# A change to a kernel

A Trainium2 kernel in Tile. Each change is traced through the code before it is run; then its result is given, and at the end why.

## The inputs

From the reference program:

~~~python
D_MODEL = 1024
BATCH = 1
SEQ = 1024
DEPTH = 2
PE_DIM = 256
EPS = 1e-6
NEG = -1e30
F32 = jnp.float32
CHUNK = 128
RET_HEADS = 4
RET_DK = 128
RET_DV = 256
ML_HEADS = 4
ML_DK = 128
ML_DV = 256
ML_CONV = 4
ML_F_BIAS_LO = 3.0
ML_F_BIAS_HI = 6.0
AB_SIZES = (RET_HEADS * RET_DK, RET_HEADS * RET_DK, RET_HEADS * RET_DV, RET_HEADS * RET_DV,
            ML_HEADS * ML_DK, ML_HEADS * ML_DK, ML_HEADS * ML_DV, ML_HEADS, ML_HEADS,
            ML_HEADS * ML_DV, ML_HEADS * ML_DV)
AB_IN = sum(AB_SIZES)
AB_MIX = RET_HEADS * RET_DV + ML_HEADS * ML_DV
NSA_HEADS = 16
NSA_GROUPS = 4
NSA_HPG = NSA_HEADS // NSA_GROUPS
NSA_DH = 64
CMP_STRIDE = 16
CMP_LEN = 2 * CMP_STRIDE
CMP_HIDDEN = 128
SEL_BLOCK = 64
SEL_TOPN = 4
WINDOW = 512
Q_BLOCK = 64
NSA_W = NSA_HEADS * NSA_DH
NSA_KV = NSA_GROUPS * NSA_DH
S5_GROUPS = 32
S5_GROUP_CH = 16
S5_STATE = 64
S5_WIDTH = S5_GROUPS * S5_GROUP_CH
CD_IN = sum(CD_SIZES)
CD_MIX = NSA_W + S5_WIDTH
~~~

## The kernel

This version passes the check below. Parts that the changes do not touch are left out, as marked.

~~~python
from contextlib import ExitStack
import numpy as np
import concourse.bass as bass
import concourse.tile as tile
from concourse import mybir
import concourse._compat as _compat
def _quiet(msg, *args, **kwargs):
    pass
_compat.warn_once_per_call_stack = _quiet
_compat.log.warn_once_per_call_stack = _quiet
FT = mybir.dt.float32
FR = mybir.dt.float32r
AF = mybir.ActivationFunctionType
OP = mybir.AluOpType
AX = mybir.AxisListType
PSUM = bass.MemoryType.PSUM
DRAM = bass.MemoryType.DRAM
S = 1024
D = 1024
NT = 8
# ... lines 21 to 45 left out
    tt = 128 * np.arange(8)[None, :, None] + q[:, :, None]
# ... lines 47 to 78 left out
def body(tc, A, out, dbg=None):
# ... lines 80 to 82 left out
    def pool(name, bufs=1, **k):
        return ctx.enter_context(tc.tile_pool(name=name, bufs=bufs, **k))
    cst = pool("cst")
    dram = pool("dram", space=DRAM)
    wraw = pool("wraw", 2)
    wsp = pool("wsp", 6)
    sm = pool("sm", 4)
    px_ = ExitStack()
    psA = px_.enter_context(tc.tile_pool(name="psA", bufs=3, space=PSUM))
    psB = px_.enter_context(tc.tile_pool(name="psB", bufs=5, space=PSUM))
# ... lines 93 to 98 left out
    def const_load(p, name, bufs=1):
# ... lines 100 to 103 left out
    ident = C("ident")
# ... lines 105 to 108 left out
    def row_ap(ap, n, p=128):
        return bass.AP(tensor=ap.tensor, offset=ap.offset, ap=[[0, p], [1, n]])
    def mm(o, l, r, start, stop, **k):
        return t.matmul(o, l, r, start=start, stop=stop, **k)
    last_load, pre = [None], {}
    def load_w(w, segs, kt0, nk=2, gain=None, wp=None):
        n = sum(b for _, b in segs)
        wp = wp or wsp
        gain = gain or pre.get(id(w))
        tiles = [pl.tile([128, 2, 512], dt, name=nm, tag=nm) for pl, dt, nm in ((wraw, FT, "raw"), (wp, FR, "whi"), (wp, FR, "wlo"))]
        if nk > 2:
            tiles = [x.rearrange("p a (b n) -> p (a b) n", n=1024 // nk) for x in tiles]
        raw, hi, lo = (x[:, :nk, :n] for x in tiles)
        o = 0
        for c0, b in segs:
            last_load[0] = nc.sync.dma_start(raw[:, :, o:o + b],
                              w[kt0 * 128:(kt0 + nk) * 128, c0:c0 + b].rearrange("(k p) c -> p k c", p=128))
# ... lines 126 to 132 stand in the diff
                v.scalar_tensor_tensor(lo[:, k], raw[:, k], gain(kt0 + k), hi[:, k].bitcast(FT),
                                       op0=OP.mult, op1=OP.subtract)
        return hi, lo
    def chunk(w, segs, nkt=8, kt0=0, gain=None, pack=True):
        if pack and sum(b for _, b in segs) <= 256:
            x = [load_w(w, segs, kt0 + 4 * k, 4, gain) for k in range(nkt // 4)]
            return [tuple(y[:, 2 * j:2 * j + 2] for y in c) for c in x for j in range(2)]
        return [load_w(w, segs, kt0 + 2 * k, 2, gain) for k in range(nkt // 2)]
    def proj_tok(ps, uT, i, ck, n, c0=0, nkt=8, start=True, stop=True):
        uh, ul = uT
        for k in range(nkt):
            wh, wl = ck[k // 2]
            wh, wl = wh[:, k % 2, c0:c0 + n], wl[:, k % 2, c0:c0 + n]
# ... lines 146 to 149 left out
    def proj_col(ps, uT, half, ck, c0, m=128, nkt=8):
        uh, ul = uT
        for k in range(nkt):
            wh, wl = ck[k // 2]
            wh, wl = wh[:, k % 2, c0:c0 + m], wl[:, k % 2, c0:c0 + m]
            a, b = uh(k, half=half), ul(k, half=half)
            mm(ps, wh, a, k == 0, False)
            mm(ps, wh, b, False, False)
            mm(ps, wl, a, False, k == nkt - 1)
    def act_tiles(p, name):
        hi, lo = zip(*([p.tile([128, 8, 512], FR, name=f"{name}{a}{i}") for a in "hl"] for i in range(2)))
# ... lines 161 to 167 left out
    def transpose_split(x, i, hi, lo, nk=8, off=None):
        for k4 in range(0, nk, 4):
# ... lines 170 to 173 left out
            ps3 = ps[:, :n4 * 128].rearrange("p (k n) -> p k n", k=n4)
# ... lines 175 to 180 left out
        v.tensor_scalar(a, ms, scale, EPS, op0=OP.mult, op1=OP.add)
# ... lines 182 to 186 left out
    yD = dram.tile([S, D], FT, name="yD")
    s5D = dram.tile([128, 32, 704], FT, name="s5D")
    h5D = dram.tile([16, 32, 256], FT, name="h5D")
    qD = dram.tile([128, 16, S], FT, name="qD")
    kD = dram.tile([4, 2, 128, S], FT, name="kD")
    vD = dram.tile([S, 8, 2, 64], FT, name="vD")
    akD = dram.tile([NA, S], FT, name="akD")
    acD = dram.tile([NA, 64], FT, name="acD")
# ... lines 195 to 201 stand in the diff
    xin = A["x"][0]
    ph1 = ExitStack()
    ph2 = ExitStack()
    p1 = ph1.enter_context(tc.tile_pool(name="p1", bufs=1, side="right", reuse_waits="tile"))
    p2 = ph2.enter_context(tc.tile_pool(name="p2", bufs=2, reuse_waits="tile"))
    uT, uhi, ulo = act_tiles(p1, "u")
    W1 = A["cd_w_in"][0]
# ... lines 209 to 211 left out
    ps = psB.tile([128, 512], FT, name="gnp", tag="psB")
# ... lines 213 to 227 left out
    def s5_prepare(e):
# ... lines 229 to 232 left out
        def tt(o, a, b, op):
            v.tensor_tensor(o, a, b, op=op)
        sml = p.tile([128, 10, 32], FT, name="sml", tag="o2")
        ar, ai, ld, x, th, l2, a1, cr, ci, tq = (sml[:, k, :] for k in range(10))
        an = p.tile([32, 2, 2, 64], FT, name="an", tag="MX", bufs=2)
        for k, src in enumerate((A["s5_a_re"][0], A["s5_a_im"][0])):
# ... lines 239 to 242 left out
        ps = psB.tile([128, 512], FT, name="anp", tag="psB")
# ... lines 244 to 248 left out
        tt(x, ar, ld, OP.mult)
        tt(th, ai, ld, OP.mult)
        shp = [128, 32, 9]
        ml = p.tile(shp, FT, name="ml", tag="wt")
        tn = p.tile(shp, FT, name="tn", tag="tmp5")
        pr = p.tile(shp, FT, name="pr")
# ... lines 255 to 262 stand in the diff
            v.tensor_scalar(q, q, 12582912.0, -12582912.0, op0=OP.add, op1=OP.add)
            v.scalar_tensor_tensor(dst, q, -C1, tn, op0=OP.mult, op1=OP.add)
            v.scalar_tensor_tensor(dst, q, -C2, dst, op0=OP.mult, op1=OP.add)
            if add:
                v.tensor_scalar(dst, dst, add, None, op0=OP.add)
            v.tensor_scalar(dst, dst, 3.1415925, -3.1415925, op0=OP.min, op1=OP.max)
# ... lines 269 to 278 stand in the diff
        def rotate(oc, os, xc, xs, yc, ys, tmp):
            tt(oc, xc, yc, OP.mult)
            tt(tmp, xs, ys, OP.mult)
            tt(oc, oc, tmp, OP.subtract)
            tt(os, xs, yc, OP.mult)
            tt(tmp, xc, ys, OP.mult)
# ... lines 285 to 295 left out
        v.tensor_copy(rough[:, :, :, 1], fine[:, :, :, 7])
        for n in (1, 2, 4, 8):
            double(rough, 1, min(n, 15 - n), n)
        yield
        tt(l2, ar, ar, OP.mult)
# ... lines 301 to 312 stand in the diff
        B, JB = p.tile([128, 32, 16], FT, name="B5"), p.tile([128, 32, 16], FT, name="JB")
        bre, bim = (A[n][0].rearrange("g p c -> p g c") for n in ("s5_b_re", "s5_b_im"))
        nc.sync.dma_start(B[0:64], bre)
# ... lines 316 to 319 left out
        bb, jb = p.tile([128, 32, 16], FT, name="bb"), p.tile([128, 32, 16], FT, name="jb")
# ... lines 321 to 329 left out
        cc, jc = B, JB
        cre, cim = (A[n][0].rearrange("g c p -> (g c) p") for n in ("s5_c_re", "s5_c_im"))
        for m in range(4):
            for k, dst in enumerate((cc, jc)):
                cn = p.tile([128, 128], FT, name="cn", tag="MX", bufs=2)
                rows = slice(m * 128, (m + 1) * 128)
                nc.sync.dma_start(cn[:, 0:64], (cre, cim)[k][rows, :])
                nc.sync.dma_start(cn[:, 64:128], (cim, cre)[k][rows, :])
                ps = psB.tile([128, 512], FT, name="ctp", tag="psB")
                t.transpose(ps[:, :128], cn, ident)
                d = dst[:, m * 8:(m + 1) * 8, :]
                sv = ps[:, :128].rearrange("p (g c) -> p g c", g=8)
                v.tensor_scalar(d[0:64], sv[0:64], -1.0 if k else 1.0, None, op0=OP.mult)
                v.tensor_scalar(d[64:128], sv[64:128], -1.0, None, op0=OP.mult)
# ... lines 344 to 351 stand in the diff
            tmp = p.tile([128, 2, 9, 16], FT, name="tmp5", tag="tmp5")
            def power(o, n, l0, x1, p1, x2, p2, op):
                sh = [128, 2, n, 16]
                a = lambda z: z[:, gs, None, :].to_broadcast(sh)
                w = lambda z: z[:, gs, l0:l0 + n][:, :, :, None].to_broadcast(sh)
                tt(o, a(x1), w(p1), OP.mult)
# ... lines 358 to 372 stand in the diff
            nc.gpsimd.dma_start(s5D[:, gs, 192:448], MO.rearrange("p q a n -> p q (a n)"))
            yield
            MC = p.tile([128, 2, 2, 128], FT, name="MC", tag="MX", bufs=2)
            sh = [128, 2, 16, 8]
            u4 = lambda z: z.rearrange("p q (a b) -> p q a b", a=16)
            rg = lambda z: rough[:, z, gs, :, None].to_broadcast(sh)
# ... lines 379 to 384 left out
            ps = psB.tile([128, 512], FT, name="vtp", tag="psB")
            for k in range(2):
                t.transpose(ps[:, k * 128:(k + 1) * 128], vt[:, k, :, :], ident)
            p4 = ps[:, :256].rearrange("p (q n) -> p q n", q=2)
            s.activation(MA[:, :, 0:128], p4, AF.Copy)
            s.activation(MA[:, :, 128:192], p4[:, :, 0:64], AF.Copy)
# ... lines 391 to 399 stand in the diff
        nc.sync.dma_start(x, bass.AP(tensor=A["consts"].tensor, offset=A["consts"][0, DC0 + h * 128].offset,
                                  ap=[[A["consts"].shape[1], 128], [512, 2], [1, 128]]))
        return x
    gL = [float((1.0 - 2.0 ** (-5.0 - h)) ** 128) for h in range(4)]
    def halve(hi, lo, src, eng=v):
        s.activation(hi, src, AF.Copy)
        eng.tensor_tensor(lo, src, hi.bitcast(FT), op=OP.subtract)
    def parts(name, shape, bufs=2):
# ... lines 408 to 413 left out
        s.activation(dst, z_ps, AF.Tanh, scale=0.5)
        v.scalar_tensor_tensor(dst, dst, 1.0, z_ps, op0=OP.add, op1=OP.mult)
    def values_in(ck, n, extra=None):
# ... lines 417 to 425 left out
            ps = psA.tile([128, 512], FT, name="pj", tag="psA")
# ... lines 427 to 431 left out
    def cell(c, scf, q, kz, vc, st, n, decay):
        sc = parts("s", [128, 128])
        halve(*sc, scf)
        yp = psB.tile([128, 512], FT, name="yp", tag="psB")
# ... lines 436 to 438 left out
        if c < NT - 1:
# ... lines 440 to 442 left out
            if st is None:
                s.activation(ns[:, :n], kp[:, :n], AF.Copy)
            else:
                v.scalar_tensor_tensor(ns[:, :n], st[:, :n], decay, kp[:, :n], op0=OP.mult, op1=OP.add)
            st = ns
        return yp, st
    def y_tile():
        return p2.tile([128, 4, 256], FT, name="y", tag="y")
    PZ = 2
    def retention_head(h):
        kcols, vcols = [(h * 128, 128), (512 + h * 128, 128)], [(1024 + h * 256, 256), (2048 + h * 256, 256)]
        Z = []
        def z_in(i, ps):
            if i % 4 == 0:
                Z.append(p2.tile([128, 4, 256], FT, name="z", tag="z"))
            gate_z(ps, Z[-1][:, i % 4, :])
            if h or i > PZ:
                next(prep, None)
            if h == 0 and i > 4:
                next(prep, None)
        if h == 0:
            X = {i: load_x(i) for i in range(2)}
            norm_in(0, X[0][0])
            with tc.issue_after(X[1][1].ins):
                cV = chunk(W0, vcols)
            X.update({i: load_x(i) for i in (2, 3)})
            vals = values_in(cV, 512, z_in)
            for i in range(NT):
# ... lines 471 to 481 left out
        for half in range(2):
            for m in range(2):
                ps = psA.tile([128, 512], FT, name="pj", tag="psA")
# ... lines 485 to 564 left out
        gl = sm.tile([4, 8], FT, name="gl", tag="gl", bufs=1)
# ... lines 566 to 601 left out
        ps = psB.tile([128, 512], FT, name="spp", tag="psB")
# ... lines 603 to 626 left out
                ps = psA.tile([128, 512], FT, name="pj", tag="psA")
# ... lines 628 to 642 left out
        st, Y = None, []
# ... lines 644 to 687 left out
            ps = psA.tile([128, 512], FT, name="pj", tag="psA")
            proj_tok(ps, uT, i, cO, 512)
            th = p2.tile([128, 256], FT, name="th", tag="z")
# ... lines 691 to 702 left out
            th = p2.tile([128, 256], FT, name="th", tag="z")
# ... lines 704 to 708 left out
    prep = s5_prepare(e3)
# ... lines 710 to 713 left out
        rows_ = p2.tile([64, 128], FT, name="rows", tag="sh")
# ... lines 715 to 719 left out
        ps = psB.tile([128, 512], FT, name="colp", tag="psB")
# ... lines 721 to 727 left out
    for _ in prep:
# ... lines 729 to 748 left out
        def next(self):
            self.n += 1
            return self.p[self.pat[(self.n - 1) % len(self.pat)]]
# ... lines 752 to 754 left out
    def local(hi, lo):
        return (lambda k, i=None: hi[:, k, :]), (lambda k, i=None: lo[:, k, :])
    def in_pairs(front, proj, after=None, order=tuple(range(NT))):
        T = {0: front(order[0]), 1: front(order[1])}
# ... lines 759 to 771 left out
    def split_tile(pw, x, nk=8, bufs=3):
        x2 = pw.tile([128, 2, 8, 128], FR, name="mhl", tag="thl", bufs=bufs)
        hi, lo = x2[:, 0], x2[:, 1]
        transpose_split(x, 0, hi, lo, nk)
        return hi, lo
    def out_stage(pw, src, w, kt0, ext, gain, sink, nkt=8, after=None):
        wq = square_weights(w, ext, gain, kt0, nkt)
# ... lines 779 to 797 left out
    def gate_stage(pw, layer, ext, src, dst, nxt=None, ppD=None, order=tuple(range(NT)), ph=None, late=()):
        wq = square_weights(A["pe_gate"][layer], ext)
# ... lines 800 to 806 left out
        def front(i):
# ... lines 808 to 814 left out
            X = h1, split_tile(pw, h1, bufs=3 if nxt else 4)
            if ppD is None:
                pt = pw.tile([128, 512], FT, name="pt", tag="th2", bufs=2)[:, :256]
# ... lines 818 to 821 left out
                pTs[i] = pT = pw.tile([128, 2, 2, 128], FR, name="pT", tag="pT", bufs=2)
# ... lines 823 to 838 left out
            ps = psA.tile([128, 512], FT, name="gp", tag="psA")
# ... lines 840 to 847 left out
        us, pTs = {}, {}
        def turn(i):
            if i > 0:
                transpose_split(us.pop(i - 1), 0, nxt[0][(i - 1) // 4], nxt[1][(i - 1) // 4], off=((i - 1) % 4) * 128)
            if i < NT:
                h1 = us[i]
                u = us[i] = pw.tile([128, D], FT, name="u1", tag="u1", bufs=1)
                ms = sm.tile([128, 1], FT, name="ms", tag="ms")
                s.activation(u, h1, AF.Square, accum_out=ms)
                r = rstd_of(ms, 1, 1.0 / D, "rs")
                v.tensor_scalar(u, h1, r, None, op0=OP.mult)
# ... lines 859 to 884 left out
        hs = slice(hf * 512, (hf + 1) * 512)
# ... lines 886 to 903 left out
    uT = (acc1(vh), acc1(vl))
    halves = [[x[:, :, hf * 512:(hf + 1) * 512] for hf in range(2)] for x in (vh, vl)]
    with ExitStack() as e:
        pw = e.enter_context(tc.tile_pool(name="pw", bufs=1, reuse_waits="tile"))
# ... lines 908 to 910 left out
    if dbg is not None and dbg["stop"] == "l0":
        nc.sync.dma_start(dbg["o"], hD[1])
# ... lines 913 to 915 left out
        return
    with tc.issue_after(last_load[0].ins):
# ... lines 918 to 937 stand in the diff
        for c in range(2):
            ck = chunk(W1, [(512 * c, 512)])
            for half in range(2):
                for m in range(4):
                    ps = pz[0][0].tile([128, 512], FT, name="pj", tag=pz[0][1])
                    proj_col(ps, uT, half, ck, m * 128)
                    qs = pd[0].tile([128, 2, 512], FR, name="qst", tag="st")
                    for b in range(2):
                        src = ps[b * 64:(b + 1) * 64, :]
# ... lines 947 to 952 left out
        ck = chunk(W1, [(1536 + 64 * (m // 2) if m % 2 == 0 else 2048 + 64 * (m // 2), 64) for m in range(8)])
        for gg in range(4):
            for half in range(2):
                ps = pz[0][0].tile([128, 512], FT, name="pj", tag=pz[0][1])
# ... lines 957 to 962 left out
        ck = chunk(W1, [(1792, 256), (2304, 256)])
        for i in range(NT):
            ps = pz[0][0].tile([128, 512], FT, name="pj", tag=pz[0][1])
# ... lines 966 to 976 left out
                ps = pz[0][0].tile([128, 512], FT, name="pj", tag=pz[0][1])
                proj_tok(ps[:, :n], uT, i, ck, n)
                zt = pd[0].tile([128, 2, 512], FT, name="zt", tag="st").rearrange("p a n -> p (a n)")
# ... lines 980 to 987 left out
    def group(gg):
        K = {}
        for b in (1, 0):
            kh = wsp.tile([128, 2, 512], FR, name="kh", tag="whi").rearrange("p a b -> p (a b)")
            kl = wsp.tile([128, 2, 512], FR, name="kl", tag="wlo").rearrange("p a b -> p (a b)")
            vt = wsp.tile([128, 2, 512], FR, name="vt", tag=("whi", "wlo")[b]).rearrange("p a (i d) -> p (a i) d", d=128)
            rows = slice(64 * b, 64 * b + 64)
# ... lines 995 to 999 left out
            K[b] = kh, kl, vt
        return K
    with ExitStack() as e:
        ed = ExitStack()
        pd = [ed.enter_context(tc.tile_pool(name="pd", bufs=3, reuse_waits="tile"))]
        e5 = ExitStack()
# ... lines 1006 to 1038 stand in the diff
                qs = slice(q * 128, (q + 1) * 128)
                mm(s1[:, qs], M[:, q, 0:128], U[:, q, :], True, True)
                mm(s2[:, qs], M[:, q, 64:192], U[:, q, :], True, True)
            cosT, sinT = M[:, :, 576:704], M[:, :, 704:832]
            t1 = pb.tile([128, 2, 128], FT, name="t1", tag="t1", bufs=1)
            t2 = pb.tile([128, 2, 128], FT, name="t2", tag="t2", bufs=1)
# ... lines 1045 to 1047 left out
            for q in range(2):
                gq = b * 2 + q
                v.tensor_tensor_scan(t1[:, q, :], rho[:, gq:gq + 1].to_broadcast([128, 128]), t1[:, q, :], 0.0,
                                     op0=OP.mult, op1=OP.add)
            co = pb.tile([128, 2, 128], FT, name="co", tag="co")
            so = pb.tile([128, 2, 128], FT, name="so", tag="so")
            g.memset(co[:, :, 0:1], 0.0)
            g.memset(so[:, :, 0:1], 0.0)
            v.tensor_tensor(co[:, :, 1:], t1[:, :, :127], cosT[:, :, :127], op=OP.mult)
            v.tensor_tensor(so[:, :, 1:], t1[:, :, :127], sinT[:, :, :127], op=OP.mult)
            core[b] = M, U, co, so
        def core_out(b):
            M, U, co, so = core.pop(b)
# ... lines 1061 to 1074 stand in the diff
                next(gen)
            if b > 0:
                core_out(b - 1)
# ... lines 1078 to 1092 stand in the diff
        n1 = ctx.enter_context(tc.tile_pool(name="n1", bufs=1, reuse_waits="tile"))
        nq = ctx.enter_context(tc.tile_pool(name="nq", bufs=3, reuse_waits="tile"))
        pd[0] = e.enter_context(tc.tile_pool(name="pd2", bufs=3, side="right", reuse_waits="tile"))
# ... lines 1096 to 1107 left out
        for kv in range(2):
            ck = chunk(W1, [(1024 + 256 * kv, 256)])
# ... lines 1110 to 1113 left out
                    ps = psA.tile([128, 512], FT, name="pj", tag="psA")
# ... lines 1115 to 1163 left out
        for _ in range(9):
# ... lines 1165 to 1167 left out
        nh = ctx.enter_context(tc.tile_pool(name="nh", bufs=2, reuse_waits="tile"))
        ep = ExitStack()
        pC = ep.enter_context(tc.tile_pool(name="pC", bufs=1, space=PSUM, reuse_waits="tile"))
# ... lines 1171 to 1177 stand in the diff
            q3 = nq.tile([128, 4, 128], FR, name="q3", tag="q3", bufs=3)
# ... lines 1179 to 1185 stand in the diff
            for h in range(4):
                mm(ps[:, h * 64:h * 64 + w], q2[:, h, :], kcH[:, gg, :w], True, False)
                mm(ps[:, h * 64:h * 64 + w], q3[:KA, h, :], kcL[:KA, gg, :w], False, True)
            sc = nh.tile([128, 4, 64], FT, name="scc", tag="scc")
            m4 = nh.tile([128, 4], FT, name="m4", tag="m4")
# ... lines 1191 to 1231 left out
            ps = pC.tile([128, 512], FT, name="co", tag="pc")
# ... lines 1233 to 1238 left out
        for n, _ in enumerate(gen):
# ... lines 1240 to 1245 left out
    W2 = A["cd_w_out"][0]
    ext1 = Ext(dict(x=xf), "xxwxwwxw")
    with ExitStack() as e:
        np_ = e.enter_context(tc.tile_pool(name="np", bufs=2, reuse_waits="tile"))
        n2 = e.enter_context(tc.tile_pool(name="n2", bufs=2, reuse_waits="tile"))
        pT = e.enter_context(tc.tile_pool(name="pT", bufs=3, space=PSUM, reuse_waits="tile"))
        pV = e.enter_context(tc.tile_pool(name="pV", bufs=1, space=PSUM, reuse_waits="tile"))
        pF = e.enter_context(tc.tile_pool(name="pF", bufs=1, space=PSUM, reuse_waits="tile"))
        pf = e.enter_context(tc.tile_pool(name="pf", bufs=1, side="right", reuse_waits="tile"))
        nc.scalar.dma_start(gts, gD)
        def split(dst_shape, ps, tag, bufs):
            hi = n2.tile([128, 512], FR, name=tag + "h", tag=tag + "h", bufs=bufs)
            lo = n2.tile([128, 512], FR, name=tag + "l", tag=tag + "l", bufs=bufs)
# ... lines 1259 to 1261 left out
        def scores(K, q2, q3, i, b, mask0, sums):
            nk = 128 * (i + 1) if b == 0 else 128 * min(i + 1, 5)
            k0 = 128 * (i + 1) - nk
            mask = mask0 if b == 0 else wmask[:, 640 - nk:]
            cuts = [(0, nk)] if nk <= 512 else [(0, nk // 2), (nk // 2, nk)]
            P = []
            for h in range(4):
                pr = np_.tile([128, (S, 640)[b]], FT, name="pr", tag=f"pr{b}", bufs=(5, 4)[b])
                nm = nh.tile([128, 2], FT, name="nm", tag="nm", bufs=8)
                for c, (x, y) in enumerate(cuts):
                    ps = pS.tile([128, 512], FT, name="sc", tag="sc")
                    mm(ps[:, :y - x], q2[:, h, :], K[0][:, k0 + x:k0 + y], True, False)
                    pace[0] = mm(ps[:, :y - x], q3[:KA, h, :], K[1][:KA, k0 + x:k0 + y], False, True)
                    v.tensor_tensor_reduce(pr[:, x:y], ps[:, :y - x], mask[:, x:y], op0=OP.add, op1=OP.min, scale=-1.0,
                                           scalar=nm[:, 0:1] if c else 3e38, accum_out=nm[:, c:c + 1])
                c = len(cuts) - 1
                s.activation(pr[:, :nk], pr[:, :nk], AF.Exp, scale=-1.0, bias=nm[:, c:c + 1],
# ... lines 1279 to 1285 stand in the diff
                ps = pT.tile([128, 512], FT, name="pt", tag="pt")
                for h in range(4):
                    t.transpose(ps[:, h * 128:(h + 1) * 128], P[h][:, k * 128:(k + 1) * 128], ident)
                hi, lo = split(128, ps, "pth", 3)
# ... lines 1290 to 1314 stand in the diff
                return ps
# ... lines 1316 to 1357 stand in the diff
                while (3, i) not in ready:
                    yield
                rows = slice(i * 128, (i + 1) * 128)
                hv = [slice(hf * 512, (hf + 1) * 512) for hf in range(2)]
# ... lines 1362 to 1365 left out
                T = turn(x, 2)
                yield
                ms = sm.tile([128, 2], FT, name="ms2", tag="ms2")
                for hf in range(2):
                    v.tensor_tensor(y[hf], y[hf], product(T, wq[hf], 2), op=OP.add)
                    s.activation(ftile(), y[hf], AF.Square, accum_out=ms[:, hf:hf + 1])
                    yield
                v.tensor_tensor(ms[:, 0:1], ms[:, 0:1], ms[:, 1:2], op=OP.add)
                r = rstd_of(ms[:, 0:1], 1, 1.0 / D, "rs")
                for hf in range(2):
# ... lines 1376 to 1389 stand in the diff
            while credit[0] > 0.99:
                credit[0] -= 1
                with tc.issue_after(pace[0].ins), tc.high_priority(offset=FOFF):
                    next(fill, None)
        FOFF = -1000
        for n, (gg, i) in enumerate(units):
            rows = slice(i * 128, (i + 1) * 128)
            cols = slice(256 * gg, 256 * gg + 256)
            zt = n2.tile([128, 256], FT, name="zn", tag="zn", bufs=3)
            nc.sync.dma_start(zt, zD[rows, cols])
            if n % 8 == 2 and gg < 3:
                KV[gg + 1] = group(gg + 1)
            if n + 1 < len(units) and n + 1 not in hs_:
                hs_[n + 1] = head(*units[n + 1])
# ... lines 1404 to 1430 stand in the diff
        for _ in fill:
            pass
# ... lines 1433 to 1439 stand in the diff
    qx_ = ExitStack()
    psB = qx_.enter_context(tc.tile_pool(name="psB2", bufs=5, space=PSUM, reuse_waits="tile"))
    psA = qx_.enter_context(tc.tile_pool(name="psA2", bufs=3, space=PSUM, reuse_waits="tile"))
    with ExitStack() as e:
        pw = e.enter_context(tc.tile_pool(name="pw4", bufs=1, reuse_waits="tile"))
        def late_tile(i, y):
            rows = slice(i * 128, (i + 1) * 128)
# ... lines 1447 to 1450 left out
            gp = pw.tile([128, D], FT, name="lg", tag="lg")
            nc.sync.dma_start(gp, row_ap(A["norm_post"][1], D))
            T = split_tile(pw, x, 2, bufs=4)
            for hf in range(2):
                hs = slice(hf * 512, (hf + 1) * 512)
# ... lines 1456 to 1478 left out
def kernel(**inputs):
# ... lines 1480 to 1483 left out
    arrays, A = {}, {}
    fixed = {"consts": CONST, "augq": AUGQ}
    for name, shape in list(_INS.items()) + [(k, c.shape) for k, c in fixed.items()]:
        a = fixed[name] if name in fixed else np.ascontiguousarray(inputs[name])
        assert tuple(a.shape) == tuple(shape)
# ... lines 1489 to 1495 stand in the diff
~~~

## The check

Each version is built for the chip and then run in the instruction-level simulator with its race detector on. The run must end, and the outputs must be finite and agree with the reference within bounds. A version can fail by a data race, a semaphore race, a deadlock, NaN or inf, wrong values, a read of memory that it has not written, or a refusal by the build. The simulator fills memory that was never written with NaN and refuses most reads of bytes that still belong to an earlier tile. Tile gives a tile its slot at its first write; tiles of one tag take their slots in the order in which the code first writes them, while other ready work may be reordered; a deadlock over slots is found when the kernel is built.

## Change 1, to the kernel above

~~~diff
--- before.py
+++ after.py
@@ -126,7 +126,7 @@
             o += b
         if gain is None:
             s.activation(hi, raw, AF.Copy)
-            v.tensor_tensor(lo, raw, hi.bitcast(FT), op=OP.subtract)
+            (v if wp is wsp else g).tensor_tensor(lo, raw, hi.bitcast(FT), op=OP.subtract)
         else:
             for k in range(nk):
                 s.activation(hi[:, k], raw[:, k], AF.Copy, scale=gain(kt0 + k))
@@ -195,7 +195,7 @@
     aqD = dram.tile([NA, 16, S], FT, name="aqD")
     zD = dram.tile([S, S], FT, name="zD")
     mixN = dram.tile([S, S], FT, name="mixN")
-    mixS = dram.tile([128, 8, 512], FT, name="mixS")
+    mixS = dram.tile([512, 8, 128], FT, name="mixS")
     rho = cst.tile([128, 32], FT, name="rho")
     hD = [dram.tile([S, D], FT, name=f"hD{i}") for i in range(3)]
     W0 = A["ab_w_in"][0]
@@ -255,8 +255,8 @@
         pi = p.tile(shp, FT, name="pi")
         q = p.tile(shp, FT, name="q5", tag="vt")
         for l in range(9):
-            v.tensor_scalar(ml[:, :, l], x, float(l), None, op0=OP.mult)
-            v.tensor_scalar(tn[:, :, l], th, float(l), None, op0=OP.mult)
+            v.tensor_scalar(ml[:, :, l], x, float(8 - l), None, op0=OP.mult)
+            v.tensor_scalar(tn[:, :, l], th, float(8 - l), None, op0=OP.mult)
         s.activation(ml, ml, AF.Exp)
         for dst, turn, add in ((pi, 0.0, 0.0), (pr, 0.25, float(np.pi / 2))):
             v.tensor_scalar(q, tn, float(1.0 / PI2), turn, op0=OP.mult, op1=OP.add)
@@ -269,10 +269,10 @@
             s.activation(dst, dst, AF.Sin)
         fine = p.tile([128, 2, 32, 8], FT, name="fine")
         rough = p2.tile([128, 1024], FT, name="rough", tag="oo", bufs=1).rearrange("p (a g n) -> p a g n", a=2, g=32)
-        v.tensor_copy(fine[:, 0, :, 0], pr[:, :, 8])
-        v.tensor_copy(fine[0:64, 1, :, 0], pi[0:64, :, 8])
-        v.tensor_scalar(fine[64:128, 1, :, 0], pi[64:128, :, 8], -1.0, None, op0=OP.mult)
-        v.tensor_copy(rho, ml[:, :, 8])
+        v.tensor_copy(fine[:, 0, :, 0], pr[:, :, 0])
+        v.tensor_copy(fine[0:64, 1, :, 0], pi[0:64, :, 0])
+        v.tensor_scalar(fine[64:128, 1, :, 0], pi[64:128, :, 0], -1.0, None, op0=OP.mult)
+        v.tensor_copy(rho, ml[:, :, 0])
         tt(pr, pr, ml, OP.mult)
         tt(pi, pi, ml, OP.mult)
         yield
@@ -301,12 +301,12 @@
         tt(tq, ai, ai, OP.mult)
         tt(l2, l2, tq, OP.add)
         v.reciprocal(l2, l2)
-        v.tensor_scalar(a1, pr[:, :, 1], -1.0, None, op0=OP.add)
+        v.tensor_scalar(a1, pr[:, :, 7], -1.0, None, op0=OP.add)
         tt(cr, a1, ar, OP.mult)
-        tt(tq, pi[:, :, 1], ai, OP.mult)
+        tt(tq, pi[:, :, 7], ai, OP.mult)
         tt(cr, cr, tq, OP.add)
         tt(cr, cr, l2, OP.mult)
-        tt(ci, pi[:, :, 1], ar, OP.mult)
+        tt(ci, pi[:, :, 7], ar, OP.mult)
         tt(tq, a1, ai, OP.mult)
         tt(ci, ci, tq, OP.subtract)
         tt(ci, ci, l2, OP.mult)
@@ -344,8 +344,10 @@
         hs = p.tile([16, 2, 128], FT, name="hs")
         zr = p.tile([16, 32, 16], FT, name="zr", tag="MX", bufs=2)
         v.memset(zr, 0.0)
+        dcol = p.tile([16, 32], FT, name="dcol")
+        nc.gpsimd.dma_start(dcol, A["s5_d"][0].rearrange("(g c) -> c g", c=16))
         for k in range(8):
-            nc.gpsimd.dma_start(h5D[:, :, 16 * k:16 * k + 16], zr)
+            nc.gpsimd.dma_start(h5D[:, :, 128 + 16 * k:144 + 16 * k], zr)
         yield
         for b in range(16):
             gs = slice(b * 2, b * 2 + 2)
@@ -358,15 +360,15 @@
                 tt(tmp[:, :, :n, :], a(x2), w(p2), OP.mult)
                 tt(o, o, tmp[:, :, :n, :], op)
             vt = p.tile([128, 2, 8, 16], FT, name="vt", tag="vt")
-            power(vt, 8, 0, bb, pr, jb, pi, OP.add)
+            power(vt, 8, 1, bb, pr, jb, pi, OP.add)
             yield
             wt = p.tile([128, 2, 9, 16], FT, name="wt", tag="wt")
             power(wt, 9, 0, cc, pr, jc, pi, OP.add)
             yield
             MO = p.tile([128, 2, 2, 128], FT, name="MO", tag="MX", bufs=2)
-            v.tensor_copy(MO[:, :, 0, :].rearrange("p q (l c) -> p q l c", l=8), wt[:, :, 1:9, :])
+            v.tensor_copy(MO[:, :, 0, :].rearrange("p q (l c) -> p q l c", l=8), wt[:, :, 0:8, :])
             o2 = p.tile([128, 2, 8, 16], FT, name="o2", tag="o2")
-            power(o2, 8, 1, jc, pr, cc, pi, OP.subtract)
+            power(o2, 8, 0, jc, pr, cc, pi, OP.subtract)
             yield
             v.tensor_copy(MO[0:64, :, 1, :], o2[0:64].rearrange("p q l c -> p q (l c)"))
             v.tensor_scalar(MO[64:128, :, 1, :], o2[64:128].rearrange("p q l c -> p q (l c)"), -1.0, None, op0=OP.mult)
@@ -391,9 +393,12 @@
             nc.gpsimd.dma_start(s5D[:, gs, 0:192], MA)
             ps = psB.tile([128, 512], FT, name="hp", tag="psB")
             for k in range(2):
-                mm(ps[:16, k * 128:(k + 1) * 128], bb[:, b * 2 + k, :], wt[:, k, 0:8, :].rearrange("p l c -> p (l c)"), True, True)
+                mm(ps[:16, k * 128:(k + 1) * 128], bb[:, b * 2 + k, :], wt[:, k, 1:9, :].rearrange("p l c -> p (l c)"), True, True)
             s.activation(hs, ps[:16, :256].rearrange("p (q n) -> p q n", q=2), AF.Copy)
-            nc.gpsimd.dma_start(h5D[:, gs, 128:256], hs)
+            for k in range(2):
+                v.scalar_tensor_tensor(hs[:, k, 112:128], ident[:16, :16], dcol[:, b * 2 + k:b * 2 + k + 1],
+                                       ps[:16, k * 128 + 112:k * 128 + 128], op0=OP.mult, op1=OP.add)
+            nc.gpsimd.dma_start(h5D[:, gs, 0:128], hs)
             yield
     def decay(h):
         x = p2.tile([128, 2, 128], FT, name="dx", tag="dx")
@@ -918,20 +923,12 @@
         for x, y in ((akD, "augk"), (acD, "augc")):
             nc.sync.dma_start(x, A["consts"][64:64 + NA, LAY[y][0]:LAY[y][0] + LAY[y][1]])
         nc.sync.dma_start(aqD, A["augq"])
-    def proj_perm(ps, uT, l, ck, n):
-        uh, ul = uT
-        for k in range(8):
-            wh, wl = ck[k // 2]
-            wh, wl = wh[:, k % 2, :n], wl[:, k % 2, :n]
-            a, b = uh(k, l=l), ul(k, l=l)
-            mm(ps, a, wh, k == 0, False)
-            mm(ps, a, wl, False, False)
-            mm(ps, b, wh, False, k == 7)
     LAST = [7, 6, 5, 0, 1, 2, 3, 4]
     NL = 1
     gD = dram.tile([128, 8, 48], FT, name="gD")
-    y5D = dram.tile([128, 8, 512], FT, name="y5D")
-    z5D = dram.tile([128, 8, 512], FT, name="z5D")
+    uD = dram.tile([512, 8, 128], FT, name="uD")
+    y5D = dram.tile([512, 8, 128], FT, name="y5D")
+    z5D = dram.tile([512, 8, 128], FT, name="z5D")
     ppD = dram.tile([S, D], FT, name="ppD")
     pz = [(psA, "psA")]
     def nsa_projections(pd):
@@ -1006,33 +1003,31 @@
         ps5 = e5.enter_context(tc.tile_pool(name="ps5", bufs=1, reuse_waits="tile"))
         e4 = ExitStack()
         pb = e4.enter_context(tc.tile_pool(name="pb", bufs=2, reuse_waits="tile"))
-        Sn = ps5.tile([128, 32, 8, 16], FT, name="Sn", tag="Sn")
-        dsk = ps5.tile([128, 512], FT, name="dsk")
-        nc.sync.dma_start(dsk, row_ap(A["s5_d"][0], 512))
-        Yn = ps5.tile([128, 8, 512], FT, name="Yn")
         gen = nsa_projections(pd)
+        ck = chunk(W1, [(3632, 512)])
+        for m in range(4):
+            for half in range(2):
+                ps = psA.tile([128, 512], FT, name="pj", tag="psA")
+                proj_col(ps, uT, half, ck, m * 128)
+                us = pb.tile([128, 8, 64], FT, name="us", tag="us")
+                s.activation(us, ps.rearrange("p (k l) -> p l k", l=8), AF.Copy)
+                nc.sync.dma_start(uD[m * 128:(m + 1) * 128, :, half * 64:half * 64 + 64], us)
         for _ in range(8):
             next(gen)
-        ck = chunk(W1, [(3632, 512)])
-        for l in range(8):
-            ps = psA.tile([128, 512], FT, name="pj", tag="psA")
-            proj_perm(ps, uT, l, ck, 512)
-            s.activation(Sn[:, :, 7 - l, :], ps.rearrange("p (g c) -> p g c", g=32), AF.Copy)
-            v.tensor_tensor(Yn[:, l, :], ps, dsk, op=OP.mult)
         core = {}
+        def group_rows(x, gq):
+            return bass.AP(tensor=x.tensor, offset=x[gq * 16, 0, 0].offset, ap=[[128, 8], [1024, 16], [1, 128]])
         def core_in(b):
             M = pb.tile([128, 2, 832], FT, name="M", tag="M", bufs=3)
             g2 = slice(b * 2, b * 2 + 2)
             nc.sync.dma_start(M[:, :, 0:192], s5D[:, g2, 0:192])
             nc.sync.dma_start(M[:, :, 320:832], s5D[:, g2, 192:704])
             for q in range(2):
-                nc.sync.dma_start(M[:, q, 192:320], bass.AP(tensor=h5D.tensor, offset=h5D[0, b * 2 + q, 16].offset,
+                nc.sync.dma_start(M[:, q, 192:320], bass.AP(tensor=h5D.tensor, offset=h5D[0, b * 2 + q, 0].offset,
                                                             ap=[[16, 8], [32 * 256, 16], [1, 128]]))
-            ut = psB.tile([128, 512], FT, name="utp", tag="psB")
+            U = pb.tile([128, 2, 128], FT, name="U", tag="U", bufs=3)
             for q in range(2):
-                t.transpose(ut[:, q * 128:(q + 1) * 128], Sn[:, b * 2 + q, :, :], ident)
-            U = pb.tile([128, 2, 128], FT, name="U", tag="U")
-            s.activation(U, ut[:, :256].rearrange("p (q k) -> p q k", q=2), AF.Copy)
+                nc.sync.dma_start(U[:, q, :], group_rows(uD, b * 2 + q))
             s1 = psB.tile([128, 512], FT, name="s1", tag="psB")
             s2 = psB.tile([128, 512], FT, name="s2", tag="psB")
             for q in range(2):
@@ -1061,14 +1056,13 @@
             yp = psB.tile([128, 512], FT, name="y5", tag="psB")
             for q in range(2):
                 qs = slice(q * 128, (q + 1) * 128)
-                mm(yp[:, qs], U[:, q, :], M[:, q, 192:320], True, False)
-                mm(yp[:, qs], co[:, q, :], M[:, q, 320:448], False, False)
-                mm(yp[:, qs], so[:, q, :], M[:, q, 448:576], False, True)
+                mm(yp[:, qs], M[:, q, 192:320], U[:, q, :], True, False)
+                mm(yp[:, qs], M[:, q, 320:448], co[:, q, :], False, False)
+                mm(yp[:, qs], M[:, q, 448:576], so[:, q, :], False, True)
+            Y = pb.tile([128, 2, 128], FT, name="Y", tag="Y")
+            s.activation(Y, yp[:, :256].rearrange("p (q k) -> p q k", q=2), AF.Gelu_apprx_tanh)
             for q in range(2):
-                yv = Yn[:, :, (b * 2 + q) * 16:(b * 2 + q + 1) * 16]
-                v.tensor_tensor(yv, yv, yp[:, q * 128:(q + 1) * 128].rearrange("p (l c) -> p l c", l=8), op=OP.add)
-            yv = Yn[:, :, b * 32:(b + 1) * 32]
-            s.activation(yv, yv, AF.Gelu_apprx_tanh)
+                nc.sync.dma_start(group_rows(y5D, b * 2 + q), Y[:, q, :])
         for b in range(17):
             if b < 16:
                 core_in(b)
@@ -1078,15 +1072,17 @@
         e4.close()
         e4 = ExitStack()
         pb = e4.enter_context(tc.tile_pool(name="pg", bufs=2, reuse_waits="tile"))
-        nc.sync.dma_start(y5D, Yn)
         ck = chunk(W1, [(4144, 512)])
-        for l in range(8):
-            ps = psA.tile([128, 512], FT, name="pj", tag="psA")
-            proj_perm(ps, uT, l, ck, 512)
-            z5 = pb.tile([128, 512], FT, name="z5", tag="z5")
-            s.activation(z5, ps, AF.Tanh, scale=0.5)
-            v.scalar_tensor_tensor(z5, z5, 1.0, ps, op0=OP.add, op1=OP.mult)
-            nc.sync.dma_start(z5D[:, l, :], z5)
+        for m in range(4):
+            for half in range(2):
+                ps = psA.tile([128, 512], FT, name="pj", tag="psA")
+                proj_col(ps, uT, half, ck, m * 128)
+                z5 = pb.tile([128, 512], FT, name="z5", tag="z5")
+                s.activation(z5, ps, AF.Tanh, scale=0.5)
+                z6 = pb.tile([128, 8, 64], FT, name="z6", tag="z6")
+                v.scalar_tensor_tensor(z6, z5.rearrange("p (k l) -> p l k", l=8), 1.0,
+                                       ps.rearrange("p (k l) -> p l k", l=8), op0=OP.add, op1=OP.mult)
+                nc.sync.dma_start(z5D[m * 128:(m + 1) * 128, :, half * 64:half * 64 + 64], z6)
         e4.close()
         e5.close()
         ed.close()
@@ -1171,7 +1167,7 @@
         pS = ep.enter_context(tc.tile_pool(name="pS", bufs=2, space=PSUM, reuse_waits="tile"))
         pz[0] = pS, "sc"
         KA = 64 + NA
-        units = [(gg, i) for gg in range(3) for i in range(NT)] + [(3, i) for i in LAST]
+        units = [(gg, i) for gg in range(3) for i in (0, 7, 1, 6, 2, 5, 3, 4)] + [(3, i) for i in LAST]
         def head(gg, i):
             rows = slice(i * 128, (i + 1) * 128)
             q2 = nq.tile([128, 4, 128], FR, name="q2", tag="q2", bufs=3)
@@ -1179,7 +1175,7 @@
             nc.sync.dma_start(q2.bitcast(FT), qD[:, 4 * gg:4 * gg + 4, rows])
             nc.sync.dma_start(q3[0:64].bitcast(FT), qD[0:64, 4 * gg:4 * gg + 4, rows])
             nc.sync.dma_start(q3[64:KA].bitcast(FT), aqD[:, 4 * gg:4 * gg + 4, rows])
-            o6 = nh.tile([128, 3, 4, 128], FT, name="o6", tag="o6")
+            o6 = nh.tile([128, 2, 4, 128], FT, name="o6", tag="o6")
             w = 8 * (i + 1)
             ps = pC.tile([128, 512], FT, name="cs", tag="pc")
             pc3 = ps[:, :256].rearrange("p (h j) -> p h j", h=4)
@@ -1279,7 +1275,7 @@
                              accum_out=sums[:, b, h:h + 1])
                 P.append(pr)
             return P, k0, nk
-        def values(K, P, k0, nk, o6, b):
+        def values(K, P, k0, nk, ob, b):
             acc = pV.tile([128, 512], FT, name="av", tag="av")
             n = nk // 128
             for k in range(n):
@@ -1290,25 +1286,27 @@
                 vb = K[2][:, k0 // 128 + k, :]
                 mm(acc, vb, hi, k == 0, False)
                 pace[0] = mm(acc, vb, lo, False, k == n - 1)
-            ob = n2.tile([128, 512], FT, name="ob", tag="ob", bufs=1)
-            s.activation(ob, acc, AF.Copy)
-            ps = pT.tile([128, 512], FT, name="ot", tag="pt")
-            for h in range(4):
-                t.transpose(ps[:, h * 128:(h + 1) * 128], ob[:, h * 128:(h + 1) * 128], ident)
-            s.activation(o6[:, 1 + b].rearrange("p h d -> p (h d)"), ps, AF.Copy)
+            lo_, up = slice(0, 64), slice(64, 128)
+            here, there = (up, lo_) if b else (lo_, up)
+            oc = n2.tile([128, 512], FT, name="oc", tag="oc", bufs=1)
+            s.activation(oc[here], acc[there], AF.Copy)
+            v.tensor_tensor(ob[here], acc[here], oc[here], op=OP.add)
         def filler():
             def ftile(name="fin", tag="fin"):
                 return pf.tile([128, 512], FT, name=name, tag=tag, bufs=4 if tag == "fo" else 3)
+            def parts_of(x, hi, lo, eng):
+                s.activation(hi, x, AF.Copy)
+                eng.tensor_tensor(lo, x, hi.bitcast(FT), op=OP.subtract)
+            def local_parts(x, nk, eng):
+                hi = pf.tile([128, 4, 256], FR, name="fhi", tag="fhi")[:, :, :128]
+                lo = pf.tile([128, 4, 256], FR, name="flo", tag="flo")[:, :, :128]
+                parts_of(x, hi[:, :nk], lo[:, :nk], eng)
+                return local(hi, lo)
             def turn(x, nk):
                 ps = pF.tile([128, 512], FT, name="ft", tag="pf")
                 for k in range(nk):
                     t.transpose(ps[:, k * 128:(k + 1) * 128], x[:, k * 128:(k + 1) * 128], ident)
-                hi = pf.tile([128, 4, 128], FR, name="fhi", tag="fhi")
-                lo = pf.tile([128, 4, 128], FR, name="flo", tag="flo")
-                ps3 = ps[:, :nk * 128].rearrange("p (k n) -> p k n", k=nk)
-                s.activation(hi[:, :nk], ps3, AF.Copy)
-                v.tensor_tensor(lo[:, :nk], ps3, hi[:, :nk].bitcast(FT), op=OP.subtract)
-                return local(hi, lo)
+                return local_parts(ps[:, :nk * 128].rearrange("p (k n) -> p k n", k=nk), nk, v)
             def product(T, ck, nk):
                 ps = pF.tile([128, 512], FT, name="fp", tag="pf")
                 proj_tok(ps, T, 0, ck, 512, nkt=nk)
@@ -1316,42 +1314,57 @@
             def weights(w, kt0, nk):
                 return [[load_w(w, [(hf * 512, 512)], kt0 + 2 * k, 2, wp=xf) for k in range(nk // 2)] for hf in range(2)]
             wg = weights(A["s5_w_glu"][0], 0, 4)
-            for l in range(8):
-                y = ftile()
-                nc.sync.dma_start(y, y5D[:, l, :])
-                T = turn(y, 4)
-                yield
-                z5 = ftile()
-                nc.sync.dma_start(z5, z5D[:, l, :])
-                z1 = ftile("z1", "fo")
-                s.activation(z1, product(T, wg[0], 4), AF.Copy)
-                yield
-                th = ftile("th", "fo")
-                s.activation(th, product(T, wg[1], 4), AF.Tanh, scale=0.5)
-                v.scalar_tensor_tensor(th, th, 1.0, z1, op0=OP.add, op1=OP.mult)
-                v.scalar_tensor_tensor(th, th, 0.25, z5, op0=OP.mult, op1=OP.mult)
-                nc.sync.dma_start(mixS[:, l, :], th)
-                yield
-            for src, w, kt0, nk, dst, add in ((mixS.rearrange("k l c -> (k l) c"), W2, 8, 4, yD, False),
+            for l0 in range(0, 8, 2):
+                hi = pf.tile([128, 4, 256], FR, name="fhi", tag="fhi")
+                lo = pf.tile([128, 4, 256], FR, name="flo", tag="flo")
+                for j in range(2):
+                    y = ftile().rearrange("p (a k) -> p a k", a=4)
+                    nc.sync.dma_start(y, y5D[:, 7 - l0 - j, :].rearrange("(a p) k -> p a k", p=128))
+                    parts_of(y, hi[:, :, j * 128:j * 128 + 128], lo[:, :, j * 128:j * 128 + 128], g)
+                for m in range(4):
+                    rows = slice(m * 128, m * 128 + 128)
+                    z5 = ftile()[:, :256].rearrange("p (l k) -> p l k", l=2)
+                    nc.sync.dma_start(z5, z5D[rows, l0:l0 + 2, :])
+                    ps = pF.tile([128, 2, 256], FT, name="gl", tag="pf")
+                    for hf in range(2):
+                        for k in range(4):
+                            wh, wl = (x[:, k % 2, rows] for x in wg[hf][k // 2])
+                            mm(ps[:, hf], wh, hi[:, k], k == 0, False)
+                            mm(ps[:, hf], wh, lo[:, k], False, False)
+                            mm(ps[:, hf], wl, hi[:, k], False, k == 3)
+                    th = ftile("th", "fo")[:, :256]
+                    s.activation(th, ps[:, 1], AF.Tanh, scale=0.5)
+                    v.scalar_tensor_tensor(th, th, 1.0, ps[:, 0], op0=OP.add, op1=OP.mult)
+                    th = th.rearrange("p (l k) -> p l k", l=2)
+                    g.scalar_tensor_tensor(th, th, 0.25, z5, op0=OP.mult, op1=OP.mult)
+                    nc.sync.dma_start(mixS[rows, l0:l0 + 2, :], th)
+                    yield
+            for src, w, kt0, nk, dst, add in ((None, W2, 8, 4, yD, False),
                                               (A["p"][1, 0], A["pe_proj"][1], 0, 2, ppD, False),
                                               (mixN[:, 0:512], W2, 0, 4, yD, True),
                                               (mixN[:, 512:768], W2, 4, 2, yD, True)):
                 wq = weights(w, kt0, nk)
                 for i in range(NT):
-                    rows = slice(i * 128, (i + 1) * 128)
                     x = ftile()
-                    nc.sync.dma_start(x[:, :nk * 128], src[rows, :])
-                    T = turn(x, nk)
-                    yield
+                    if src is None:
+                        to = dst.rearrange("(k l) c -> l k c", l=8)[i]
+                        x = x.rearrange("p (a k) -> p a k", a=4)
+                        nc.sync.dma_start(x, mixS[:, i, :].rearrange("(a p) k -> p a k", p=128))
+                        T = local_parts(x, 4, g)
+                    else:
+                        to = dst[i * 128:(i + 1) * 128, :]
+                        nc.sync.dma_start(x[:, :nk * 128], src[i * 128:(i + 1) * 128, :])
+                        T = turn(x, nk)
+                        yield
                     for hf in range(2):
                         hs = slice(hf * 512, (hf + 1) * 512)
                         y = ftile("fy", "fo")
                         s.activation(y, product(T, wq[hf], nk), AF.Copy)
                         if add:
                             y0 = ftile()
-                            nc.sync.dma_start(y0, dst[rows, hs])
+                            nc.sync.dma_start(y0, to[:, hs])
                             g.tensor_tensor(y, y, y0, op=OP.add)
-                        nc.sync.dma_start(dst[rows, hs], y)
+                        nc.sync.dma_start(to[:, hs], y)
                         yield
             wq = wlast[0] = [[load_w(W2, [(hf * 512, 512)], 6, 2)] for hf in range(2)]
             for i in LAST[:-NL]:
@@ -1376,14 +1389,14 @@
                     gp, x = ftile(), ftile()
                     nc.sync.dma_start(gp, row_ap(A["norm_post"][1][hv[hf]], 512))
                     nc.sync.dma_start(x, hD[1][rows, hv[hf]])
-                    v.scalar_tensor_tensor(y[hf], y[hf], r, gp, op0=OP.mult, op1=OP.mult)
+                    g.scalar_tensor_tensor(y[hf], y[hf], r, gp, op0=OP.mult, op1=OP.mult)
                     g.tensor_tensor(y[hf], y[hf], x, op=OP.add)
                     nc.sync.dma_start(hD[2][rows, hv[hf]], y[hf])
                 yield
         wlast = [None]
         fill = filler()
         credit, pace = [0.0], [None]
-        share = {0: 32, 1: 34, 2: 30, 3: 70}
+        share = {0: 30, 1: 30, 2: 28, 3: 66}
         ready = {}
         def step(gg, n):
             credit[0] += share[gg] * n / 66
@@ -1404,27 +1417,33 @@
             q2, q3, o6, mg = hs_.pop(n)
             sums = nh.tile([128, 2, 4], FT, name="sums", tag="sums")
             cf = nh.tile([128, 3, 4], FT, name="cf", tag="cf")
+            ob = n2.tile([128, 512], FT, name="ob", tag="ob", bufs=1)
             K = KV[gg]
             nw, ns = min(i + 1, 5), i + 1
             Pw = scores(K[1], q2, q3, i, 1, None, sums)
             step(gg, nw / 2)
             Ps = scores(K[0], q2, q3, i, 0, mg, sums)
             step(gg, ns / 2)
-            values(K[1], *Pw, o6, 1)
+            values(K[1], *Pw, ob, 1)
             step(gg, nw / 2)
-            values(K[0], *Ps, o6, 0)
+            values(K[0], *Ps, ob, 0)
             step(gg, ns / 2)
+            ps = pT.tile([128, 512], FT, name="ot", tag="pt")
+            for h in range(4):
+                t.transpose(ps[:, h * 128:(h + 1) * 128], ob[:, h * 128:(h + 1) * 128], ident)
+            s.activation(o6[:, 1].rearrange("p h d -> p (h d)"), ps, AF.Copy)
             gv = gts[:, i, 12 * gg:12 * gg + 12].rearrange("p (h b) -> p b h", b=3)
             v.reciprocal(sums, sums)
             ge = g if n + 1 < len(units) else v
             g.tensor_copy(cf[:, 0, :], gv[:, 0, :])
             v.tensor_tensor(cf[:, 1:3, :], sums, gv[:, 1:3, :], op=OP.mult)
-            o3 = o6[:, :, :, 0:64]
-            ge.tensor_tensor(o3, o3, o6[:, :, :, 64:128], op=OP.add)
-            ge.tensor_tensor(o3, o3, cf[:, :, :, None].to_broadcast([128, 3, 4, 64]), op=OP.mult)
-            ge.tensor_tensor(o3[:, 0], o3[:, 0], o3[:, 1], op=OP.add)
-            ge.tensor_tensor(o3[:, 0], o3[:, 0], o3[:, 2], op=OP.add)
-            ge.tensor_tensor(zt.rearrange("p (h d) -> p h d", h=4), zt.rearrange("p (h d) -> p h d", h=4), o3[:, 0], op=OP.mult)
+            oc, ow = o6[:, 0, :, 0:64], o6[:, 1].rearrange("p h (b d) -> p h b d", b=2)
+            ge.tensor_tensor(oc, oc, o6[:, 0, :, 64:128], op=OP.add)
+            ge.tensor_tensor(oc, oc, cf[:, 0, :, None].to_broadcast([128, 4, 64]), op=OP.mult)
+            ge.tensor_tensor(ow, ow, cf[:, 1:3, :, None].rearrange("p b h o -> p h b o").to_broadcast([128, 4, 2, 64]), op=OP.mult)
+            ge.tensor_tensor(oc, oc, ow[:, :, 0], op=OP.add)
+            ge.tensor_tensor(oc, oc, ow[:, :, 1], op=OP.add)
+            ge.tensor_tensor(zt.rearrange("p (h d) -> p h d", h=4), zt.rearrange("p (h d) -> p h d", h=4), oc, op=OP.mult)
             if gg < 3 or i in LAST[-NL:]:
                 nc.sync.dma_start(mixN[rows, cols], zt)
             ready[gg, i] = zt
@@ -1433,7 +1452,7 @@
     if dbg is not None and dbg["stop"] in ("nsa", "mix1"):
         nc.sync.dma_start(dbg["o"][:, :1024], mixN)
         if dbg["stop"] == "mix1":
-            nc.sync.dma_start(dbg["o"][:, 1024:], mixS.rearrange("k l c -> (k l) c"))
+            nc.sync.dma_start(dbg["o"][:, 1024:], mixS.rearrange("c l k -> (k l) c"))
         ctx.close()
         return
     ep.close()
@@ -1489,7 +1508,7 @@
         arrays[f"in_{name}_dram"] = a
         A[name] = nc.dram_tensor(f"in_{name}_dram", a.shape, mybir.dt.from_np(a.dtype), kind="ExternalInput").ap()
     out = nc.dram_tensor("out_0_dram", (1, S, D), mybir.dt.float32, kind="ExternalOutput").ap()
-    with _tile.TileContext(nc, schedule_with_timeline_sim=True) as tc:
+    with _tile.TileContext(nc) as tc:
         body(tc, A, out[0])
     r = _run(nc, [arrays], core_ids=[0])
     return r.results[0]["out_0_dram"]
~~~

### Trace

1. Hunks in order.
- `load_w`: without a gain, the residual moves to `g` when `wp` is not `wsp`.
- `mixS` becomes [512, 8, 128]. The `l` axis of `ml`/`tn` is reversed, and the readers of index 8/1 move to 0/7.
- New `dcol`; the zero half of `h5D` moves to 128:256; `power` offsets and the `MO` slice move; `hs` gains the skip term and goes to 0:128.
- `proj_perm` goes; `uD`, `y5D`, `z5D` are [512, 8, 128]. `Sn`, `dsk`, `Yn` go; `us` and `Y` come, and `U` gets 3 bufs.
- `core_in`/`core_out`: new loads, swapped matmul operands. Gate projection by columns.
- `units` reordered; `o6` [128,2,4,128]; `values` writes `ob`, new `oc`; the filler is rewritten; `share` changes; the tail arithmetic changes; `TileContext` loses an argument.

2. Powers. Index l now holds power 8-l. `fine[...,0]` and `rho` used power 8 and now read index 0, which is power 8. `a1`, `cr`, `ci` need power 1 and read index 7. `vt` with l0=1 gives power 7-l: row 0 holds 7, row 3 holds 4, row 7 holds 0. The `U` row from `group_rows` is l*16+c with l the natural token offset, because `us` is "p (k l) -> p l k". Token l must be weighted by power 7-l up to the chunk end, so they agree. Before, `Sn[:, :, 7 - l, :]` held the reversal instead.

3. Outputs. `wt` column l has power 8-l, and `MO` takes 0:8, so column l belongs to token 7-l (a token t needs power t+1). `o2` with l0=0 is reversed the same way. `Y` and `y5D` are therefore reversed in l. Does the reader know? `y5D[:, 7 - l0 - j, :]` yields token l0+j: l0=0, j=0 reads 7; l0=6, j=1 reads 0. Consistent.

4. Toeplitz part. `M` row block j, column block l reads `h5D` block j+l at offset 0. `hs` comes from `wt[:, k, 1:9]`, whose block m is power 7-m. Input token j and output token 7-l need power 7-l-j, which is block j+l. Blocks 8 to 14 are non-causal; the zero DMAs cover columns 128 to 256. Corner (7,7) is block 14, ending at 240, inside 256. All is written.

5. Skip term. Power 0 is block 7, columns 112:128. `ident[:16,:16] * dcol[c, g] + ps` adds d on the diagonal, with input channel on the partition. `dcol` is d[g*16+c], the flat order `row_ap(A["s5_d"][0], 512)` used. The rearrange "(g c)" needs `A["s5_d"][0]` to be one-dimensional; the shape line is left out. The VectorE instruction has one PSUM tensor, one SBUF tensor and a scalar, all starting at partition 0. It overwrites part of `hs` after the activation and both touch one bank: a tracked write-after-write, ordered by the automatic semaphores. `dcol` is filled by DMA before the loop.

6. `uD`. `proj_col` half 0 gives tokens 0..511, k=0..63; half 1 goes to columns 64:128. Every [m, l, k] is written before the first `core_in`, and reads use `tensor=x.tensor`, the idiom already used on `h5D`. The offset gq*16*1024 plus [[128,8],[1024,16],[1,128]] ends, for gq=31, at row 511. The SBUF sides step partitions only in dim 0.

7. `core_out`. `M[:,q,192:320]` stationary against `U` gives [(l c), k]; the two state products have the same shape. Each q group runs start to stop before the next starts in the bank, so clearing bits harms nothing. Gelu reads a complete sum, skip included. `U` with 3 slots covers b and b-1. The weight chunk occupies 4 of 6 `wsp` slots and its matmuls are traced before `next(gen)` loads another.

8. Gate. `z6` has SBUF `z5` and PSUM `ps` inputs with the same permutation. It is stored in natural l.

9. GLU filler. `ps[:, hf]` is 256 fp32, so two fit one 2 KiB bank, and hf=0 finishes before hf=1 starts. `hi[:, k]` is 256 columns (j, k). `wg[hf][k // 2]` with `rows` picks output channels m*128 on. `z5` and `mixS[rows, l0:l0+2]` use the same token order. GpSimd operands (`th`, `z5`, `y`, `hi`, `lo`, `raw`) are all SBUF; PSUM is read only by `s` and `v`, `turn` passing `v`. The Trainium skill does not say whether GpSimd lacks `scalar_tensor_tensor`.

10. Output rows. `mixS[:, i, :]` gives tokens 8k+i, and `to` is "(k l) c -> l k c" at i: matching rows of `yD`. Later stages read blocks of 128 rows; the eight strided writes cover them all.

11. Does the filler, in program order, read `mixN` before it is written? Yields are 16 (GLU), 16, 24, 24, 24. Credit totals are 30, 60, 88, 154. The third matrix (columns 0:512) begins at call 57, inside group 1 at credit 27. Row block 0 of group 1 is unit 0, done. Call 60 reads block 1, the third unit, done. Call 63 is in group 2. Columns 512:768 begin at call 81, group 2 credit 21; unit ends in credit are 0.85, 6.4, 8.1, 13.1, 15.7, 20.4, 23.8, 28. Call 81 needs block 0, call 84 block 1 (end 8.1), call 87 block 2 (end 15.7); call 90 is in group 3. The new order of `units` holds at each.

12. Group 3 has costs 13,12,11,2,4,6,8,10 at one credit each. `wlast` loads at credit 17, after group 2's K/V are last used, so `wsp` holds 3+2 of 6 per tag. Each `zt` has 3 slots: block 5 (ends 36) is taken at 37, block 0 (ends 38) near 41, block 1 (ends 42) near 45, block 2 (ends 48) at 49. The lag is one unit, so no slot cycle appears.

13. `values`. acc partitions 0:64 and 64:128 hold the two parts of V. For b=1 `oc[64:128] = acc[0:64]`, then `ob[64:128] = acc[64:128] + oc[64:128]`; b=0 mirrors it. Unwritten halves of `oc` are not read; both halves of `ob` are written before the transposes. Starts 0 and 64 are aligned. The transposed columns are (b d) per head, `ow` is [p,h,b,d], and `cf[:,1:3]` permuted gives [p,h,b]: b=0 selection, b=1 window, as `sums[:, b]`. Both sums use slot 0 in `oc`, then multiply `zt`.

14. Space in this phase: `fhi`/`flo` add 4 KiB, `o6` drops 4 KiB, `oc` adds 2 KiB. The total cannot be formed. PSUM is 2+1+3+1+1 = 8 banks. `ps5` is left with no printed tile; how the builder treats that is not shown. The prefilled `hs_` lines are left out too.

15. Weighing. No fault follows from the printed lines. The riskiest access is the filler's read of `mixN` inside group 1 and group 2, closed by `for i in (0, 7, 1, 6, 2, 5, 3, 4)` together with the shares. What remains is a build refusal from space, the shape of `s5_d`, or GpSimd's new instruction. The forecast is a pass.

Verdict before the run: it passes the check (chance of passing: 77 in 100).

### Result

The version was refused by the build.

~~~text
ValueError: I-14154: Engine Pool is invalid for TensorScalarPtr instruction. Must be DVE. A scalar_tensor_tensor runs only on the Vector engine (DVE), and the compiler refuses the program. Use nc.vector.scalar_tensor_tensor
  line 1512, in kernel: body(tc, A, out[0])
  line 1424, in body: step(gg, nw / 2)
  line 1406, in step: next(fill, None)
  line 1339, in filler: g.scalar_tensor_tensor(th, th, 0.25, z5, op0=OP.mult, op1=OP.mult)
~~~

## Trying a fix

The message says that `scalar_tensor_tensor` exists only on the Vector engine and that the Pool engine was given it at line 1339. The build ran `body` as far as the first unit's `step(gg, nw / 2)`, whose `next(fill, None)` reached the GLU product with `z5`. Change 1 set this off by rewriting `v.scalar_tensor_tensor(th, th, 0.25, z5, ...)` with `g`. The same slip stands in the final filler stage, in `g.scalar_tensor_tensor(y[hf], y[hf], r, gp, ...)`, which the build had not yet reached. A repair can supply an engine that has the instruction. Returning just these two calls to `v` keeps every operand and the arithmetic; two Pool instructions in place of each would add work and another rounding order. The Pool `tensor_tensor` calls may stay.

~~~diff
--- before.py
+++ after.py
@@ -1337,5 +1337,5 @@
                     v.scalar_tensor_tensor(th, th, 1.0, ps[:, 0], op0=OP.add, op1=OP.mult)
                     th = th.rearrange("p (l k) -> p l k", l=2)
-                    g.scalar_tensor_tensor(th, th, 0.25, z5, op0=OP.mult, op1=OP.mult)
+                    v.scalar_tensor_tensor(th, th, 0.25, z5, op0=OP.mult, op1=OP.mult)
                     nc.sync.dma_start(mixS[rows, l0:l0 + 2, :], th)
                     yield
@@ -1390,5 +1390,5 @@
                     nc.sync.dma_start(gp, row_ap(A["norm_post"][1][hv[hf]], 512))
                     nc.sync.dma_start(x, hD[1][rows, hv[hf]])
-                    g.scalar_tensor_tensor(y[hf], y[hf], r, gp, op0=OP.mult, op1=OP.mult)
+                    v.scalar_tensor_tensor(y[hf], y[hf], r, gp, op0=OP.mult, op1=OP.mult)
                     g.tensor_tensor(y[hf], y[hf], x, op=OP.add)
                     nc.sync.dma_start(hD[2][rows, hv[hf]], y[hf])
~~~

Both printed Pool uses of the refused instruction move to the engine that the message names. Their operands are SBUF tiles starting at partition 0, and no tile, slot or order of first writes changes, so the patch adds no space. Tile makes the waits between `v` and the following `g` or DMA accesses. What remains is a fault that the early refusal hid: slots in group 3, SBUF space in later pools, or values in the rewritten GLU path. A pass is the likelier outcome. Chance of passing: 84 in 100.

The patched version passed the check.

The pass confirms that returning both calls to `v` cures the fault for the check, though the patched version was not run on a chip and neither hunk was tested alone. It gives up Pool for these two calls. "the first unit's `step(gg, nw / 2)`" is false: unit 0 ends at credit 0.91, so the second unit's step makes the call. "another rounding order" is false: two multiplies can keep the order. The lines that make `y` and the body of `rstd_of`, which returns `r`, are left out, so the try's statement that these operands start at partition 0 cannot be checked in the printed code.

## Why change 1 failed

An engine runs only the instructions that it has, whatever memory their operands lie in. The rule for this opcode comes from the build's message. Before the change both products were on `v`, which protected them.

With unit 0 at 0.91, the first step of unit 1, where i = 7, adds 2.5 * 30 / 66 = 1.14 to the credit. That carries it past 0.99, and `next(fill, None)` meets the product before the filler's first yield.

On a chip. The build refuses this version, so no program exists and nothing reaches a chip.

The trace in hindsight. Step 9 stopped short, though what it says of the operands is true. It checked memories ("GpSimd operands ... are all SBUF") and then left open whether GpSimd has the instruction. Step 15 listed it as residual risk and still forecast a pass.

The printed code gave a warning: in the passing kernel every printed `scalar_tensor_tensor` is on `v`, while `g` issues `memset`, `tensor_tensor` and the like. The diff turned `v` into `g` both in the GLU loop and in the norm tail. That is evidence rather than proof; the message supplies the rule.

Both calls stand inside `filler()`, and step 1 reduced both places to "the filler is rewritten"; no step visited the call on `y[hf]`, `r` and `gp`. The counts in step 11 (16, 16, 24, 24, 24 yields and credits 30, 60, 88, 154) hold on recount. The patched version leaves that order as it was and passed.

To carry over. When a change moves an instruction to another engine, check that the new engine accepts that opcode as well as its operands: `scalar_tensor_tensor` is refused on Pool even with every operand in SBUF. List every changed call one by one, so that a second use is seen as well.
